# A change to a kernel

A Trainium2 kernel in raw Bass. Each change is traced through the code before it is run; then its result is given, and at the end why.

## The inputs

From the reference program:

~~~python
D_MODEL = 1024
BATCH = 1
SEQ = 1024
DEPTH = 1
BRANCH_WIDTH = D_MODEL // 2
N_BRANCHES = 4
CHUNK = 64
CONV_WIDTH = 4
NORM_EPS = 1e-6
HGRN_HEADS = 4
HGRN_EXPAND = BRANCH_WIDTH // HGRN_HEADS
HGRN_FDIM = HGRN_HEADS * HGRN_EXPAND
HGRN_VDIM = BRANCH_WIDTH
HGRN_VHEAD = HGRN_VDIM // HGRN_HEADS
SSD_DINNER = BRANCH_WIDTH
SSD_HEADDIM = 64
SSD_HEADS = SSD_DINNER // SSD_HEADDIM
SSD_GROUPS = 2
SSD_HPG = SSD_HEADS // SSD_GROUPS
SSD_STATE = 64
SSD_CONV_DIM = SSD_DINNER + 2 * SSD_GROUPS * SSD_STATE
GLA_HEADS = 4
GLA_KDIM = BRANCH_WIDTH // 2
GLA_VDIM = BRANCH_WIDTH
GLA_HEAD_K = GLA_KDIM // GLA_HEADS
GLA_HEAD_V = GLA_VDIM // GLA_HEADS
GLA_GATE_RANK = 16
GLA_GATE_NORMALIZER = 16.0
LRU_WIDTH = BRANCH_WIDTH
LRU_BLOCKS = 8
LRU_BLOCK = LRU_WIDTH // LRU_BLOCKS
LRU_C = 8.0
D_FF = ((8 * D_MODEL // 3 + 255) // 256) * 256
D_IN = sum(IN_SPLITS)
F32 = jnp.float32
_first_inputs = first_inputs
_narrow_inputs = first_inputs
DEPTH_2 = 2
D_HEAD = 64
GRID_W = 64
def setup_inputs(seed=0):
    out = dict(first_inputs(seed))
    for name, value in second_inputs(seed + 1).items():
        if name != "x":
            out[name + "_2"] = value
    return out
def setup_inputs(seed=0):
    import zlib
    import numpy as np
    out = dict(_drawn_inputs(seed))
    spreads = {}
    factors = {'gla_gate_b': 3.336,
     'lru_ba': 8.0,
     'lru_bx': 5.877,
     'norm_e_2': 3.571,
     'gq_a_2': 8.0,
     'gk_a_2': 8.0,
     'rpb_a_2': 4.7,
     'gq_b_2': 8.0,
     'gk_b_2': 8.0,
     'g_cq_2': 8.0,
     'g_ckv_2': 7.996,
     'gq_c_2': 8.0,
     'gk_c_2': 8.0,
     'gq_d_2': 21.64,
     'lam_q1_2': 16.159,
     'lam_k1_2': 34.712,
     'lam_k2_2': 42.564,
     'gk_d_2': 8.0,
     'g_sub_d_2': 8.0}
    for name, (base, spread) in spreads.items():
        noise = np.random.default_rng([zlib.crc32(name.encode()), seed]).standard_normal(out[name].shape)
        drawn = base * np.exp(spread * noise) if base else spread * noise
        out[name] = __import__('jax').numpy.asarray(drawn.astype(out[name].dtype))
    for name, factor in factors.items():
        out[name] = (out[name] * factor).astype(out[name].dtype)
    return out
~~~

## The kernel

This version passes the check below. Parts that the changes do not touch are left out, as marked.

~~~python
from contextlib import ExitStack
import math
import numpy as np
import concourse.bass as bass
from concourse import mybir
F32 = mybir.dt.float32
F32R = mybir.dt.float32r
I32 = mybir.dt.int32
ALU = mybir.AluOpType
ACT = mybir.ActivationFunctionType
AX = mybir.AxisListType
P = 128
D = 1024
L = 1024
KD = D // P
# ... lines 16 to 20 left out
LX, LG, MG = 4888, 5400, 5912
# ... lines 22 to 29 left out
PC = {}
# ... lines 31 to 36 left out
    PC[_name] = _at
    _at += _n
NPAR = _at
# ... lines 40 to 45 left out
def build(nc, a):
    with ExitStack() as ctx:
# ... lines 48 to 53 left out
        XH = sb("XH", [P, KD, L], F32R)
        XL = nc.alloc_sbuf_tensor_at("XL", [P, KD, L], F32R, offset=h_at)
        AR = sb("AR", [P, 29, L])
        w_at = room()
        WR = sb("WR", [P, 4, 8, P])
        WH = sb("WH", [P, 4, 8, P], F32R)
        WL = nc.alloc_sbuf_tensor_at("WL", [P, 4, 8, P], F32R, offset=w_at)
        CST = sb("CST", [P, NCST])
        MSK = sb("MSK", [P, NLEV + 1, P], I32)
        PAR = sb("PAR", [P, NPAR])
        SM = sb("SM", [P, 40])
        PS = [ctx.enter_context(nc.psum_tensor(f"ps{i}", [P, L], F32)) for i in range(4)]
        def sem(name):
            return ctx.enter_context(nc.semaphore(name))
        s_cst_in = sem("cst_in")
        s_dve_step = sem("dve_step")
        s_act_step = sem("act_step")
        s_nsq = sem("nsq")
# ... lines 72 to 78 stand in the diff
        h_in = [sem(f"h_in{k}") for k in range(KD)]
        s_conv = sem("conv")
# ... lines 81 to 93 left out
        s_ys = sem("ys")
# ... lines 95 to 104 left out
        s_bd_zero = sem("bd_zero")
        s_bd_in = sem("bd_in")
# ... lines 107 to 109 left out
        s_lsp_in = sem("lsp_in")
# ... lines 111 to 126 left out
        s_lamv = sem("lamv")
        filled = [ctx.enter_context(nc.semaphore(f"filled{i}")) for i in range(4)]
        freed = [ctx.enter_context(nc.semaphore(f"freed{i}")) for i in range(4)]
        w_in = [ctx.enter_context(nc.semaphore(f"w_in{i}")) for i in range(4)]
        def A(i):
            return AR[:, i, :]
        def par(name, j=0, p=P):
            c = PC[name] + j
            return PAR[0:p, c:c + 1]
# ... lines 136 to 146 left out
        splits = []
        nw = [0]
        nsplit = [0]
        def bank(name):
            return J[name] % 4
# ... lines 152 to 157 stand in the diff
            return i - (i > 2)
# ... lines 159 to 174 left out
        win, wbr, wout, wfi, wfo = a["w_in"][0], a["w_branch"][0], a["w_out"][0], a["w_ffn_in"][0], a["w_ffn_out"][0]
        wie, woe, wio, woo = a["w_in_e_2"][0], a["w_out_e_2"][0], a["w_in_o_2"][0], a["w_out_o_2"][0]
        wcq, wckv = a["w_cq_b_2"][0], a["w_ckv_b_2"][0]
        def cols(w, c0, m=P, k0=0, nk=8):
            return w[k0 * P:(k0 + nk) * P, c0:c0 + m].rearrange("(k p) c -> p k c", p=P)
        @block.tensor
        def _(pe):
# ... lines 182 to 187 left out
            def weight(src, n, m=P, kp=P, nk=8, dup=False):
                w = nw[0]
                nw[0] += 1
                loads.append((src, n, m, kp, nk, dup))
                return w
            def gemm(name, src, rhs, m=P, kp=P, nk=8, dup=False):
# ... lines 194 to 197 left out
                for h in range(2):
                    for k in range(nk):
# ... lines 200 to 205 stand in the diff
                w = weight(src, n, m, P, 8, dup)
                splits.append(("weight", w, m))
                nsplit[0] += 1
# ... lines 209 to 223 stand in the diff
                for t in range(NT):
                    mm = pe.transpose(pt[:, t * P:t * P + P], src[:, t * P:t * P + P], IDENT)
                mm.then_inc(filled[n % 4], 1)
            def reduce_job(name, mat, srcs, m=P):
                pt, n = opn(name)
                pe.wait_ge(freed[n % 4], n // 4)
                for h in range(2):
                    for i, s in enumerate(srcs):
# ... lines 232 to 234 left out
            def norm(i):
                pe.wait_ge(s_sumsq, (i + 1) * (KD - 1))
                reduce_job(("norm", i), cm("o1024"), [A(28)])
# ... lines 238 to 326 left out
            def gla_q(u):
                xgemm(("q", u), cols(win, HQ + u * P if u < 4 else GQ + (u - 4) * P))
            def gla_k(u):
                xgemm(("k", u), cols(win, HF + u * P if u < 4 else GK + (u - 4) * P))
            gla_q(0)
            gla_k(0)
            for u in range(6):
# ... lines 334 to 342 stand in the diff
                    w = u - 4
# ... lines 344 to 350 left out
                for l in range(-1, NLEV):
# ... lines 352 to 362 left out
                    for kind, hh in FILL[nh].get(l, ()):
                        if kind == "g":
                            xgemm(("g", u, hh), cols(win, gc[hh]))
                        elif kind == "v":
                            xgemm(("v", u, hh), cols(win, vc[hh]))
# ... lines 368 to 370 left out
                pe.wait_ge(s_kdec, u + 1)
# ... lines 372 to 377 stand in the diff
                    pe.wait_ge(freed[bank(("vt", u, hh))], turn(("vt", u, hh)))
# ... lines 379 to 384 left out
                                       vtok[hh][:, c], start=True, stop=True)
# ... lines 386 to 391 stand in the diff
                    am = [A(23), A(12)][hh]
# ... lines 393 to 399 left out
                            mm = pe.matmul(pt[:, c], A(19)[r, c], A(16)[r, c], start=False, stop=True)
# ... lines 401 to 408 stand in the diff
                pe.wait_ge(s_conv, 6 + f + 1)
                pe.wait_ge(s_bd_in, 64)
                for i, nm in enumerate(("lr", "li")):
                    pt, n = opn((nm, f))
# ... lines 413 to 419 stand in the diff
            pe.wait_ge(s_ys, 16)
            def run(name, iters, jobs, first=None, norm=None):
# ... lines 422 to 427 left out
                for k, (ws, _) in enumerate(jobs):
# ... lines 429 to 441 stand in the diff
                with pe.Fori(0, iters) as i:
                    w, ns = w0, ns0
                    for k, (ws, rhs) in enumerate(jobs):
                        n = n0 + k
                        pe.wait_ge(freed[n % 4], i * (nj // 4) + n // 4)
                        pt = PS[n % 4]
# ... lines 448 to 461 stand in the diff
                        tot = sum(nk for _, nk in ws)
                        at = 0
                        for src, nk in ws:
                            pe.wait_ge(w_in[w % 4], i * (nwt // 4 * 16) + 16 * (w // 4 + 1))
                            for h in range(2):
                                for kk in range(nk):
                                    c = at + kk
                                    if first and k == 0 and h == 0:
                                        first(c)
# ... lines 471 to 477 left out
            for b in range(4):
                jobs.append(([(lambda i, b=b: (win, MG + b * D, i, 1, 0), 8)], None))
                jobs.append(([(lambda i, b=b: (wbr[b], 0, i, 1, 0), 4)], lambda k, b=b: A(4 * b + k)))
            run("merge", KD, jobs)
            def proj(name, w, rhs, chunks, first):
# ... lines 483 to 720 left out
        def _(sp):
# ... lines 722 to 745 left out
            for e in loads:
                if e[0] == "run":
                    _, iters, nj, body = e
# ... lines 749 to 781 left out
        def _(act):
            done = {}
            def tick(sem):
                done[sem.name] = done.get(sem.name, 0) + 1
                return done[sem.name]
            reloads = [1]
            def square(i, k):
# ... lines 789 to 792 left out
                if i != 2:
                    act.dma_start(a["spill"][k], H[:, k, :]).then_inc(s_spilled, 16)
            def rms(i):
                act.wait_ge(filled[bank(("norm", i))], turn(("norm", i)))
                act.activation(A(25), PS[bank(("norm", i))][:, :], ACT.Sqrt, bias=epsc)\
                    .then_inc(freed[bank(("norm", i))], 1)
                act.wait_ge(freed[bank(("norm", i))], turn(("norm", i)))
                if i != 2:
                    for k in range(KD):
                        act.wait_ge(s_normed, i * KD + k + 1)
                        act.activation(XH[:, k, :], A(26 + k % 3), ACT.Copy).then_inc(s_xhi, 1)
                        act.wait_ge(s_xhi, tick(s_xhi))
            def reload():
                act.wait_ge(s_spilled, 16 * KD * reloads[0])
# ... lines 807 to 816 left out
            for k in range(KD):
                act.wait_ge(filled[bank(("x", k))], turn(("x", k)))
                act.activation(H[:, k, :], PS[bank(("x", k))][:, :], ACT.Copy)\
# ... lines 820 to 823 left out
            act.activation(SM[0:8, 0:1], par("alog", 0, 8), ACT.Exp).then_inc(s_nega, 1)
            act.wait_ge(s_nega, tick(s_nega))
            def ssd_silu(k):
                act.wait_ge(s_conv, k + 1)
                act.activation(A(8 + k), A(8 + k), ACT.Silu).then_inc(s_ssd_silu, 1)
                act.wait_ge(s_ssd_silu, tick(s_ssd_silu))
            for k in range(6):
# ... lines 831 to 837 stand in the diff
                act.wait_ge(freed[bank(("sx", k))], turn(("sx", k)))
# ... lines 839 to 844 left out
            act.activation(A(1)[0:8, :], A(0)[0:8, :], ACT.Abs).then_inc(s_act_step, 1)
            act.wait_ge(s_act_step, tick(s_act_step))
            act.activation(A(1)[0:8, :], A(1)[0:8, :], ACT.Exp, scale=-1.0).then_inc(s_act_step, 1)
            act.wait_ge(s_act_step, tick(s_act_step))
# ... lines 849 to 857 left out
            act.activation(A(27)[:, 256:384], A(27)[:, 256:384], ACT.Exp).then_inc(s_dec_ready, 1)
# ... lines 859 to 868 left out
            def ssd_head(h):
# ... lines 870 to 872 left out
                act.activation(A(26), PS[bank(("seg", h))][:, :], ACT.Exp).then_inc(s_ea, 1)
                act.wait_ge(s_ea, tick(s_ea))
                act.wait_ge(s_segm, h + 1)
                act.activation(A(25), A(25), ACT.Exp).then_inc(s_lmat, 1)
                act.wait_ge(s_lmat, tick(s_lmat))
            for fz in range(4):
# ... lines 879 to 881 left out
                if fz == 2:
                    act.wait_ge(s_ys, 2)
                act.activation(A(12 + 2 * (fz % 2)), A(8 + fz), ACT.Square).then_inc(s_ysq, 1)
                act.wait_ge(s_ysq, tick(s_ysq))
                if fz % 2:
                    g = fz // 2
                    act.wait_ge(filled[bank(("yn", g))], turn(("yn", g)))
# ... lines 889 to 894 stand in the diff
                               scale=1.0 if u < 4 else 0.125).then_inc(freed[bank(("q", u))], 1)
                act.wait_ge(freed[bank(("q", u))], turn(("q", u)))
            def gla_k(u):
                act.wait_ge(filled[bank(("k", u))], turn(("k", u)))
                t = PS[bank(("k", u))]
                if u < 4:
                    act.activation(A(17), t[:, :], ACT.Sigmoid, scale=-1.0).then_inc(s_act_step, 1)
                    act.wait_ge(s_act_step, tick(s_act_step))
                    act.activation(A(18), t[:, :], ACT.Copy)\
                        .then_inc(freed[bank(("k", u))], 1)
                else:
                    act.activation(A(17), t[:, :], ACT.Copy)\
                        .then_inc(freed[bank(("k", u))], 1)
                act.wait_ge(freed[bank(("k", u))], turn(("k", u)))
            act.wait_ge(s_ys, 4)
            gla_q(0)
            gla_k(0)
            for u in range(6):
                nh = 1 if u < 4 else 2
                if u == 4:
                    act.wait_ge(filled[bank(("glr",))], turn(("glr",)))
# ... lines 916 to 925 stand in the diff
                        .then_inc(freed[bank(("gz", u))], 1)
                    act.wait_ge(freed[bank(("gz", u))], turn(("gz", u)))
                act.activation(A(19), A(18), ACT.Abs).then_inc(s_act_step, 1)
                act.wait_ge(s_act_step, tick(s_act_step))
                act.activation(A(19), A(19), ACT.Exp, scale=-1.0).then_inc(s_act_step, 1)
                act.wait_ge(s_act_step, tick(s_act_step))
                act.activation(A(19), A(19), ACT.Ln, bias=1.0).then_inc(s_lnr, 1)
                act.wait_ge(s_lnr, tick(s_lnr))
                for l in range(NLEV):
                    act.wait_ge(s_expo, u * NLEV + l + 1)
                    act.activation(A(XLEV[l % 3]), A(XLEV[l % 3]), ACT.Exp).then_inc(s_expd, 1)
                    act.wait_ge(s_expd, tick(s_expd))
                    for kind, hh in FILL[nh].get(l - 2, ()):
                        name = (kind, u, hh)
                        act.wait_ge(s_ys, 4 + u if u < 4 else 8 + 2 * (u - 4))
                        act.wait_ge(filled[bank(name)], turn(name))
                        dst = {"g": [A(26), A(14)], "v": [A(24), A(24)], "vt": [A(25), A(13)]}[kind][hh]
                        act.activation(dst, PS[bank(name)][:, :], ACT.Silu if kind == "g" else ACT.Copy)\
# ... lines 944 to 946 left out
                act.activation(A(15), A(15), ACT.Exp).then_inc(s_dec_exp, 1)
                act.wait_ge(s_dec_exp, tick(s_dec_exp))
                act.activation(A(18), A(20), ACT.Exp).then_inc(s_dec_exp, 1)
                act.wait_ge(s_dec_exp, tick(s_dec_exp))
                act.wait_ge(filled[bank(("kdt", u))], turn(("kdt", u)))
# ... lines 952 to 957 stand in the diff
                    act.wait_ge(filled[bank(("o", u, hh))], turn(("o", u, hh)))
                    t = PS[bank(("o", u, hh))]
                    act.activation(A(24), t[:, :], ACT.Copy).then_inc(s_act_step, 1)
                    act.wait_ge(s_act_step, tick(s_act_step))
# ... lines 962 to 1002 stand in the diff
                act.wait_ge(s_ys, 12 + k)
# ... lines 1004 to 1011 left out
                act.wait_ge(s_lamv, 1)
                act.activation(A(21), A(18), ACT.Tanh, scale=SM[:, 8 + k:9 + k]).then_inc(s_lru_q, 1)
                act.wait_ge(s_lru_q, tick(s_lru_q))
                act.activation(A(18), A(18), ACT.Exp, scale=SM[:, 12 + k:13 + k]).then_inc(s_lru_q, 1)
                act.wait_ge(s_lru_q, tick(s_lru_q))
                act.wait_ge(s_lru_b, k + 1)
                act.activation(A(21), A(21), ACT.Sqrt, scale=2.0).then_inc(s_lru_q, 1)
                act.wait_ge(s_lru_q, tick(s_lru_q))
                if k < 3:
                    lru_gate(k + 1)
# ... lines 1022 to 1030 left out
            act.wait_ge(s_ys, 16)
# ... lines 1032 to 1035 left out
            act.wait_ge(filled[n % 4], n // 4 + 1)
# ... lines 1037 to 1043 stand in the diff
                    if not isinstance(i, int):
# ... lines 1045 to 1054 left out
            for k in range(KD):
# ... lines 1056 to 1062 stand in the diff
                    act.wait_ge(s_hn_done, cnt["hn"])
                act.wait_ge(filled[bank(name)], turn(name))
                t = PS[bank(name)]
                act.activation(dst[0:m, :], t[0:m, :], ACT.Copy).then_inc(s_act_step, 1)
                act.wait_ge(s_act_step, tick(s_act_step))
# ... lines 1068 to 1077 left out
            def to_sbuf(name):
                act.wait_ge(filled[bank(name)], turn(name))
                act.activation(A(27), PS[bank(name)][:, :], ACT.Copy).then_inc(freed[bank(name)], 1)
                act.wait_ge(freed[bank(name)], turn(name))
            def to_tokens(name, dst):
                act.wait_ge(filled[bank(name)], turn(name))
                act.activation(dst, PS[bank(name)][:, :], ACT.Copy).then_inc(freed[bank(name)], 1)
# ... lines 1085 to 1253 left out
            def att_d():
                base = cnt["unit"]
                for s, _ in enumerate(attend("D", 32, 0.125)):
# ... lines 1257 to 1273 left out
            weave(att_b(), chain(16, prep_b(1), prep_b(2), prep_b(3)))
# ... lines 1275 to 1281 stand in the diff
            act.wait_ge(freed[bank(("lam",))], turn(("lam",)))
# ... lines 1283 to 1289 left out
            for t in range(NT):
                act.wait_ge(filled[bank(("out", t))], turn(("out", t)))
                act.activation(A(16 + t), PS[bank(("out", t))][:, :], ACT.Copy)\
# ... lines 1293 to 1297 left out
        def _(v):
            done = {}
            def tick(sem):
                done[sem.name] = done.get(sem.name, 0) + 1
                return done[sem.name]
            def TT(o, x, y, op):
                return v.tensor_tensor(o, x, y, op)
            def TS(o, x, s1, s2=None, op0=ALU.mult, op1=None):
                if op1 is None:
                    return v.tensor_scalar(o, x, s1, None, op0)
                return v.tensor_scalar(o, x, s1, s2, op0, op1)
            def STT(o, x, s, y, op0, op1):
                return v.scalar_tensor_tensor(out=o, in0=x, scalar=s, in1=y, op0=op0, op1=op1)
            def add_square(i, k):
                v.wait_ge(s_nsq, i * KD + k + 1)
                TT(A(28), A(28), A(26 + k % 2), ALU.add).then_inc(s_sumsq, 1)
                v.wait_ge(s_sumsq, tick(s_sumsq))
            def norm(i, w, then=None):
# ... lines 1316 to 1331 stand in the diff
                    v.wait_ge(h_in[k], 16 * ["wout", "ffn_out", "wout_e"].index(name) + 16)
                    v.wait_ge(filled[n % 4], n // 4 + 1)
                    TT(H[:, k, :], H[:, k, :], PS[n % 4][:, :], ALU.add).then_inc(freed[n % 4], 1)
# ... lines 1335 to 1338 left out
            def conv(src, dst, w, nf, fi, b):
                TS(dst, src, par(w, 3 * nf + fi), par(b, fi), ALU.mult, ALU.add).then_inc(s_dve_step, 1)
                v.wait_ge(s_dve_step, tick(s_dve_step))
                for s in (1, 2, 3):
                    STT(dst[:, s:L], src[:, 0:L - s], par(w, (3 - s) * nf + fi), dst[:, s:L], ALU.mult, ALU.add).then_inc((s_conv if s == 3 else s_dve_step), 1)
                    v.wait_ge((s_conv if s == 3 else s_dve_step), tick((s_conv if s == 3 else s_dve_step)))
            for k in range(1, KD):
                add_square(0, k)
            norm(0, "nmix")
            v.wait_ge(s_nega, 1)
            TS(SM[0:8, 1:2], SM[0:8, 0:1], -1.0).then_inc(s_dve_step, 1)
# ... lines 1350 to 1354 left out
            STT(A(0)[0:8, :], A(0)[0:8, :], 0.0, A(1)[0:8, :], ALU.max, ALU.add).then_inc(s_dve_step, 1)
            v.wait_ge(s_dve_step, tick(s_dve_step))
            TS(A(2)[0:8, :], A(0)[0:8, :], SM[0:8, 1:2]).then_inc(s_dt_done, 1)
# ... lines 1358 to 1367 left out
            TT(T27[:, 256:320], T27[:, 192:256], T27[:, 128:192], ALU.subtract).then_inc(s_dve_step, 1)
# ... lines 1369 to 1395 left out
            for j in range(4):
                v.wait_ge(filled[bank(("sU", j))], turn(("sU", j)))
                t = PS[bank(("sU", j))]
                for i in range(2 if j < 3 else 1):
# ... lines 1400 to 1409 left out
                    TT(sst[:, c + 1, :], sst[:, c + 1, :], t[:, i * 512:i * 512 + 512], ALU.add).then_inc(s_ssd_state, 1)
# ... lines 1411 to 1415 left out
            def ssd_head(h):
# ... lines 1417 to 1423 left out
                TT(tt(A(25)), tt(A(25)), neg, ALU.add).then_inc(s_segm, 1)
# ... lines 1425 to 1429 left out
                TT(A(21 + h % 2), A(25), A(15 + h // 4), ALU.mult).then_inc(s_dve_step, 1)
                v.wait_ge(s_dve_step, tick(s_dve_step))
                TT(A(23 + h % 2), A(26), A(13), ALU.mult).then_inc(s_mc, 1)
                v.wait_ge(s_mc, tick(s_mc))
            for k in range(4):
# ... lines 1435 to 1437 left out
                STT(A(8 + k), A(8 + k), par("sd", k), PS[bank(("y", k))][:, :], ALU.mult, ALU.add)\
                    .then_inc(freed[bank(("y", k))], 1)
                v.wait_ge(freed[bank(("y", k))], turn(("y", k)))
                TT(A(8 + k), A(8 + k), A(4 + k), ALU.mult).then_inc(s_yz, 1)
                v.wait_ge(s_yz, tick(s_yz))
                if k % 2:
                    g = k // 2
                    v.wait_ge(freed[bank(("yn", g))], turn(("yn", g)))
                    v.reciprocal(A(28), A(28)).then_inc(s_dve_step, 1)
                    v.wait_ge(s_dve_step, tick(s_dve_step))
# ... lines 1448 to 1453 stand in the diff
                nh = 1 if u < 4 else 2
# ... lines 1455 to 1458 left out
                STT(A(18), A(18), 0.0, A(19), ALU.min, ALU.subtract).then_inc(s_dve_step, 1)
                v.wait_ge(s_dve_step, tick(s_dve_step))
                if nh == 2:
                    TS(A(18), A(18), 1.0 / 16.0).then_inc(s_dve_step, 1)
                    v.wait_ge(s_dve_step, tick(s_dve_step))
                for t in range(NT):
                    c = slice(t * P, t * P + P)
                    v.tensor_tensor_scan(A(20)[:, c], CST[:, CONE:CONE + 1].to_broadcast([P, P]), A(18)[:, c],
                                            0.0, ALU.mult, ALU.add).then_inc(s_dve_step, 1)
# ... lines 1468 to 1471 left out
                def expo(l):
# ... lines 1473 to 1476 left out
                    TT(x[:, :, 0, :], mid, b[:, :, 0, :], ALU.subtract).then_inc(s_dve_step, 1)
                    v.wait_ge(s_dve_step, tick(s_dve_step))
                    TT(x[:, :, 1, :], b[:, :, 1, :], mid, ALU.subtract).then_inc(s_expo, 1)
# ... lines 1480 to 1490 left out
                for l in range(NLEV):
# ... lines 1492 to 1497 left out
                    TT(x[:, :, 0, :], x[:, :, 0, :], halves(A(17), l)[:, :, 0, :], ALU.mult).then_inc(s_dve_step, 1)
                    v.wait_ge(s_dve_step, tick(s_dve_step))
                    TT(x[:, :, 1, :], x[:, :, 1, :], halves(A(16), l)[:, :, 1, :], ALU.mult).then_inc(s_xlev, 1)
# ... lines 1501 to 1503 left out
                TT(tt(A(15)), b[:, :, P - 1:P].to_broadcast([P, NT, P]), b, ALU.subtract).then_inc(s_qdec, 1)
# ... lines 1505 to 1507 left out
                TT(A(15), A(15), A(17), ALU.mult).then_inc(s_kdec, 1)
# ... lines 1509 to 1514 stand in the diff
                v.tensor_copy(s[:, P:2 * P], t[:, 0:P]).then_inc(s_dve_step, 1)
                v.wait_ge(s_dve_step, tick(s_dve_step))
                for c in range(1, NT - 1):
                    el = A(18)[:, c * P + P - 1:c * P + P]
                    STT(s[:, (c + 1) * P:(c + 2) * P], s[:, c * P:c * P + P], el, t[:, c * P:c * P + P],
                           ALU.mult, ALU.add).then_inc((s_g_state if c == NT - 2 else s_dve_step), 1)
                    v.wait_ge((s_g_state if c == NT - 2 else s_dve_step), tick((s_g_state if c == NT - 2 else s_dve_step)))
                v.tensor_copy(SM[:, 2:3], t[:, 0:1])\
                    .then_inc(freed[bank(("U", u))], 1)
                v.wait_ge(freed[bank(("U", u))], turn(("U", u)))
                for hh in range(nh):
                    v.wait_ge(freed[bank(("on", u, hh))], turn(("on", u, hh)))
                    v.reciprocal(A(22), A(22)).then_inc(s_dve_step, 1)
                    v.wait_ge(s_dve_step, tick(s_dve_step))
                    STT(A(24), A(24), par("hnw" if u < 4 else "gnw"), A(22), ALU.mult, ALU.mult).then_inc(s_dve_step, 1)
                    v.wait_ge(s_dve_step, tick(s_dve_step))
# ... lines 1531 to 1568 stand in the diff
                    lru_conv(k + 1)
                v.wait_ge(s_lru_q, 3 * k + 2)
                TS(A(22), A(21), 1.0, None, ALU.add).then_inc(s_dve_step, 1)
                v.wait_ge(s_dve_step, tick(s_dve_step))
                v.reciprocal(A(22), A(22)).then_inc(s_dve_step, 1)
# ... lines 1574 to 1587 stand in the diff
                dst = AR[:, bass.ds(i + 16, 1), :]
                for b in range(4):
# ... lines 1590 to 1596 left out
                    if b:
                        v.tensor_tensor(dst, dst, o, ALU.add).then_inc(s_merge_add, 1)
                        v.wait_ge(s_merge_add, i * 3 + b)
            residual_norm("wout", 1)
            norm(1, "nffn")
# ... lines 1602 to 1613 left out
            TT(SM[0:64, 30:31], PAR[0:64, PC["lq1"]:PC["lq1"] + 1], PAR[0:64, PC["lk1"]:PC["lk1"] + 1], ALU.mult).then_inc(s_dve_step, 1)
            v.wait_ge(s_dve_step, tick(s_dve_step))
            TT(SM[0:64, 31:32], PAR[0:64, PC["lq2"]:PC["lq2"] + 1], PAR[0:64, PC["lk2"]:PC["lk2"] + 1], ALU.mult).then_inc(s_lam_e, 1)
            v.wait_ge(s_lam_e, tick(s_lam_e))
            def hn(x, g, m=P):
                v.wait_ge(freed[bank(("hn", cnt["hn"]))], turn(("hn", cnt["hn"])))
                cnt["hn"] += 1
                v.reciprocal(A(23)[0:m, :], A(23)[0:m, :]).then_inc(s_dve_step, 1)
# ... lines 1622 to 1843 left out
            v.wait_ge(freed[bank(("lam",))], turn(("lam",)))
            TT(SM[:, 29:30], SM[:, 33:34], SM[:, 32:33], ALU.subtract).then_inc(s_dve_step, 1)
            v.wait_ge(s_dve_step, tick(s_dve_step))
            TS(SM[:, 29:30], SM[:, 29:30], -LAM_INIT, None, ALU.add).then_inc(s_dve_step, 1)
            v.wait_ge(s_dve_step, tick(s_dve_step))
            TS(SM[:, 28:29], par("gsub"), 1.0 - LAM_INIT).then_inc(s_dve_step, 1)
# ... lines 1850 to 1855 left out
            for k in range(KD):
# ... lines 1857 to 1859 left out
                TT(H[:, k, :], H[:, k, :], PS[n % 4][:, :], ALU.add).then_inc(freed[n % 4], 1)
                v.wait_ge(freed[n % 4], n // 4 + 1)
        @block.gpsimd
        def _(pool):
            done = {}
            def tick(sem):
                done[sem.name] = done.get(sem.name, 0) + 1
                return done[sem.name]
            for e in splits:
                if e[0] == "weight":
                    _, w, m = e
                    hi, lo, full = WH[:, w % 4, :, 0:m], WL[:, w % 4, :, 0:m], WR[:, w % 4, :, 0:m]
# ... lines 1872 to 1874 left out
                    pool.tensor_tensor(lo, full, hi, ALU.subtract).then_inc(s_wsplit, 1)
                    pool.wait_ge(s_wsplit, tick(s_wsplit))
                elif e[0] == "norm":
# ... lines 1878 to 1888 stand in the diff
    cst = np.zeros((P, NCST), np.float32)
# ... lines 1890 to 1933 left out
    part = angles(t, 16, 500000.0)
# ... lines 1935 to 2002 left out
~~~

## The check

Each version is built for the chip and then run in the instruction-level simulator with its race detector on. The run must end, and the outputs must be finite and agree with the reference within bounds. A version can fail by a data race, a semaphore race, a deadlock, NaN or inf, wrong values, a read of memory that it has not written, or a refusal by the build. The simulator fills memory that was never written with NaN and refuses most reads of bytes that still belong to an earlier tile.

## Change 1, to the kernel above

~~~diff
--- before.py
+++ after.py
@@ -72,7 +72,7 @@
         s_sumsq = sem("sumsq")
         s_normed = sem("normed")
         s_xhi = sem("xhi")
-        s_xsplit = sem("xsplit")
+        s_xlo = [sem("xlo_even"), sem("xlo_odd")]
         s_whi = sem("whi")
         s_wsplit = sem("wsplit")
         s_spilled = sem("spilled")
@@ -152,6 +152,7 @@
         def turn(name):
             return J[name] // 4 + 1
         XLEV = [21, 22, 28]
+        LX_RAW, LXC, LX_GATE = [17, 24], [23, 25], [16, 26]
         FILL = {1: {0: [("g", 0)], 2: [("v", 0)], 4: [("vt", 0)]},
                 2: {-1: [("g", 0)], 0: [("g", 1)], 1: [("v", 0)], 2: [("vt", 0), ("v", 1)], 4: [("vt", 1)]}}
         def norm_turn(i):
@@ -200,6 +201,19 @@
                         mm = pe.matmul(pt[0:m, h * 512:h * 512 + 512], WR[0:kp, w % 4, k, 0:m],
                                        rhs(k)[0:kp, h * 512:h * 512 + 512], start=k == 0, stop=k == nk - 1)
                 mm.then_inc(filled[n % 4], 1)
+            def three(pt, slot, m, norm):
+                for h in range(2):
+                    first = norm is not None and h == 0
+                    passes = [(k, WH, XH) for k in range(KD)] + [(k, WL, XH) for k in range(KD)] \
+                        + [(k, WH, XL) for k in range(KD)]
+                    for i, (k, wp, xp) in enumerate(passes):
+                        if first and i < KD:
+                            pe.wait_ge(s_xhi, norm_turn(norm) * KD + k + 1)
+                        if first and xp is XL:
+                            pe.wait_ge(s_xlo[k % 2], norm_turn(norm) * (KD // 2) + k // 2 + 1)
+                        mm = pe.matmul(pt[0:m, h * 512:h * 512 + 512], wp[:, slot, k, 0:m],
+                                       xp[:, k, h * 512:h * 512 + 512], start=i == 0, stop=i == 3 * KD - 1)
+                return mm
             def xgemm(name, src, m=P, dup=False, norm=None):
                 pt, n = opn(name)
                 pe.wait_ge(freed[n % 4], n // 4)
@@ -209,15 +223,7 @@
                 pe.wait_ge(s_wsplit, nsplit[0])
                 if norm is not None:
                     splits.append(("norm", norm))
-                for h in range(2):
-                    for k in range(KD):
-                        if norm is not None and h == 0:
-                            pe.wait_ge(s_xsplit, norm_turn(norm) * KD + k + 1)
-                        for i, (wp, xp) in enumerate(((WH, XH), (WL, XH), (WH, XL))):
-                            mm = pe.matmul(pt[0:m, h * 512:h * 512 + 512], wp[:, w % 4, k, 0:m],
-                                           xp[:, k, h * 512:h * 512 + 512], start=k == 0 and i == 0,
-                                           stop=k == KD - 1 and i == 2)
-                mm.then_inc(filled[n % 4], 1)
+                three(pt, w % 4, m, norm).then_inc(filled[n % 4], 1)
             def transposes(name, src, p=P, m=P):
                 pt, n = opn(name)
                 pe.wait_ge(freed[n % 4], n // 4)
@@ -334,9 +340,6 @@
                 nh = 1 if u < 4 else 2
                 if u == 4:
                     xgemm(("glr",), cols(win, GLR, 16), m=16)
-                if u == 5:
-                    gla_q(u)
-                    gla_k(u)
                 if u < 4:
                     vc, gc = [HI + u * P], [HG + u * P]
                 else:
@@ -372,6 +375,10 @@
                 transposes(("kdt", u), A(15))
                 if u < 4:
                     gla_q(u + 1)
+                elif u == 4:
+                    gla_k(u + 1)
+                else:
+                    xgemm(("lx", 0), cols(win, LX))
                 pe.wait_ge(freed[bank(("kdt", u))], turn(("kdt", u)))
                 vtok = [A(25), A(13)]
                 for hh in range(nh):
@@ -386,6 +393,10 @@
                 mm.then_inc(filled[n % 4], 1)
                 if u < 4:
                     gla_k(u + 1)
+                elif u == 4:
+                    gla_q(u + 1)
+                else:
+                    xgemm(("lg", 0), cols(win, LG))
                 pe.wait_ge(s_a_done, u + 1)
                 pe.wait_ge(s_g_state, u + 1)
                 for hh in range(nh):
@@ -401,8 +412,6 @@
                     mm.then_inc(filled[n % 4], 1)
                     pe.wait_ge(freed[bank(("o", u, hh))], turn(("o", u, hh)))
                     reduce_job(("on", u, hh), cm("o128"), [A(21)])
-            xgemm(("lx", 0), cols(win, LX))
-            xgemm(("lg", 0), cols(win, LG))
             for f in range(4):
                 if f < 3:
                     xgemm(("lx", f + 1), cols(win, LX + (f + 1) * P))
@@ -413,7 +422,7 @@
                     pe.wait_ge(freed[n % 4], n // 4)
                     for h in range(2):
                         mm = pe.matmul(pt[:, h * 512:h * 512 + 512], A(20)[:, (i * 4 + f) * P:(i * 4 + f) * P + P],
-                                       A([17, 25][f % 2])[:, h * 512:h * 512 + 512], start=True, stop=True)
+                                       A(LXC[f % 2])[:, h * 512:h * 512 + 512], start=True, stop=True)
                     mm.then_inc(filled[n % 4], 1)
                 if f < 3:
                     xgemm(("lg", f + 1), cols(win, LG + (f + 1) * P))
@@ -429,13 +438,13 @@
                     for src, nk in ws:
                         body.append((src, n0 + k, nk))
                 loads.append(("run", iters, nj, body))
-                if norm is not None:
-                    splits.append(("norm", norm))
                 ns0 = nsplit[0]
                 per = sum(rhs is None for _, rhs in jobs)
                 if per:
                     splits.extend(("weight", w0 + i * nwt + at, P) for i in range(iters)
                                   for at, (_, rhs) in enumerate(jobs) if rhs is None)
+                    if norm is not None:
+                        splits.insert(len(splits) - per * iters + 2, ("norm", norm))
                 nsplit[0] += per * iters
                 njobs[0] += nj * iters
                 nw[0] += nwt * iters
@@ -448,14 +457,7 @@
                         if rhs is None:
                             ns += 1
                             pe.wait_ge(s_wsplit, i * per + ns)
-                            for h in range(2):
-                                for c in range(KD):
-                                    if norm is not None and k == 0 and h == 0:
-                                        pe.wait_ge(s_xsplit, norm_turn(norm) * KD + c + 1)
-                                    for part, (wp, xp) in enumerate(((WH, XH), (WL, XH), (WH, XL))):
-                                        mm = pe.matmul(pt[:, h * 512:h * 512 + 512], wp[:, w % 4, c, :],
-                                                       xp[:, c, h * 512:h * 512 + 512], start=c == 0 and part == 0,
-                                                       stop=c == KD - 1 and part == 2)
+                            mm = three(pt, w % 4, P, norm if k == 0 else None)
                             w += 1
                             mm.then_inc(filled[n % 4], 1)
                             continue
@@ -831,7 +833,8 @@
                 if k >= 2:
                     act.wait_ge(s_conv, k - 1)
                 if k == 0:
-                    act.wait_ge(s_xsplit, KD)
+                    act.wait_ge(s_xlo[0], 1 * KD // 2)
+                    act.wait_ge(s_xlo[1], 1 * KD // 2)
                 act.wait_ge(filled[bank(("sx", k))], turn(("sx", k)))
                 act.activation(A(25 + k % 2), PS[bank(("sx", k))][:, :], ACT.Copy)\
                     .then_inc(freed[bank(("sx", k))], 1)
@@ -889,6 +892,31 @@
                     act.activation(A(28), PS[bank(("yn", g))][:, :], ACT.Sqrt, bias=epsc)\
                         .then_inc(freed[bank(("yn", g))], 1)
                     act.wait_ge(freed[bank(("yn", g))], turn(("yn", g)))
+            act.activation(SM[:, 4:8], PAR[:, PC["lam"]:PC["lam"] + 4], ACT.Abs).then_inc(s_act_step, 1)
+            act.wait_ge(s_act_step, tick(s_act_step))
+            act.activation(SM[:, 4:8], SM[:, 4:8], ACT.Exp, scale=-1.0).then_inc(s_lsp_in, 1)
+            act.wait_ge(s_lsp_in, tick(s_lsp_in))
+            def lru_x(k):
+                if k >= 2:
+                    act.wait_ge(s_conv, 6 + k - 1)
+                act.wait_ge(filled[bank(("lx", k))], turn(("lx", k)))
+                act.activation(A(LX_RAW[k % 2]), PS[bank(("lx", k))][:, :], ACT.Copy)\
+                    .then_inc(freed[bank(("lx", k))], 1)
+                act.wait_ge(freed[bank(("lx", k))], turn(("lx", k)))
+            def lru_gate(k):
+                if k >= 2:
+                    act.wait_ge(s_ys, 12 + k - 1)
+                act.wait_ge(filled[bank(("lg", k))], turn(("lg", k)))
+                act.activation(A(LX_GATE[k % 2]), PS[bank(("lg", k))][:, :], ACT.Gelu_apprx_tanh)\
+                    .then_inc(freed[bank(("lg", k))], 1)
+                act.wait_ge(freed[bank(("lg", k))], turn(("lg", k)))
+            def block_diagonal():
+                act.wait_ge(s_bd_zero, 1)
+                bd = A(20).rearrange("p (i f c) -> p i f c", i=2, c=P)
+                for i, w in enumerate((a["lru_wa"][0], a["lru_wx"][0])):
+                    wv = w.rearrange("(f two) d e -> two d f e", two=2)
+                    for j in range(2):
+                        act.dma_start(bd[j * 64:j * 64 + 64, i, :, j * 64:j * 64 + 64], wv[j]).then_inc(s_bd_in, 16)
             def gla_q(u):
                 act.wait_ge(filled[bank(("q", u))], turn(("q", u)))
                 act.activation(A(16), PS[bank(("q", u))][:, :], ACT.Silu if u < 4 else ACT.Copy,
@@ -916,10 +944,6 @@
                     act.activation(A(11)[0:16, :], PS[bank(("glr",))][0:16, :], ACT.Copy)\
                         .then_inc(freed[bank(("glr",))], 1)
                     act.wait_ge(freed[bank(("glr",))], turn(("glr",)))
-                if u == 5:
-                    act.wait_ge(s_ys, 10)
-                    gla_q(u)
-                    gla_k(u)
                 if u >= 4:
                     act.wait_ge(filled[bank(("gz", u))], turn(("gz", u)))
                     act.activation(A(18), PS[bank(("gz", u))][:, :], ACT.Identity, bias=par("gb", u - 4))\
@@ -952,6 +976,11 @@
                 act.activation(A(27), PS[bank(("kdt", u))][:, :], ACT.Copy)\
                     .then_inc(freed[bank(("kdt", u))], 1)
                 act.wait_ge(freed[bank(("kdt", u))], turn(("kdt", u)))
+                if u == 4:
+                    gla_k(u + 1)
+                elif u == 5:
+                    lru_x(0)
+                    block_diagonal()
                 for hh in range(nh):
                     if hh:
                         act.wait_ge(s_ys, 8 + 2 * (u - 4) + 1)
@@ -962,41 +991,17 @@
                     act.activation(A(21), t[:, :], ACT.Square)\
                         .then_inc(freed[bank(("o", u, hh))], 1)
                     act.wait_ge(freed[bank(("o", u, hh))], turn(("o", u, hh)))
-                    if u < 4:
+                    if u < 4 or u == 4 and hh:
                         gla_q(u + 1)
+                    elif hh:
+                        lru_gate(0)
                     act.wait_ge(filled[bank(("on", u, hh))], turn(("on", u, hh)))
                     act.activation(A(22), PS[bank(("on", u, hh))][:, :], ACT.Sqrt, bias=epsc)\
                         .then_inc(freed[bank(("on", u, hh))], 1)
                     act.wait_ge(freed[bank(("on", u, hh))], turn(("on", u, hh)))
                     if u < 4:
                         gla_k(u + 1)
-            act.activation(SM[:, 4:8], PAR[:, PC["lam"]:PC["lam"] + 4], ACT.Abs).then_inc(s_act_step, 1)
-            act.wait_ge(s_act_step, tick(s_act_step))
-            act.activation(SM[:, 4:8], SM[:, 4:8], ACT.Exp, scale=-1.0).then_inc(s_lsp_in, 1)
-            act.wait_ge(s_lsp_in, tick(s_lsp_in))
-            act.wait_ge(s_bd_zero, 1)
-            bd = A(20).rearrange("p (i f c) -> p i f c", i=2, c=P)
-            for i, w in enumerate((a["lru_wa"][0], a["lru_wx"][0])):
-                wv = w.rearrange("(f two) d e -> two d f e", two=2)
-                for j in range(2):
-                    act.dma_start(bd[j * 64:j * 64 + 64, i, :, j * 64:j * 64 + 64], wv[j]).then_inc(s_bd_in, 16)
-            def lru_x(k):
-                if k >= 2:
-                    act.wait_ge(s_conv, 6 + k - 1)
-                act.wait_ge(filled[bank(("lx", k))], turn(("lx", k)))
-                act.activation(A([16, 24][k % 2]), PS[bank(("lx", k))][:, :], ACT.Copy)\
-                    .then_inc(freed[bank(("lx", k))], 1)
-                act.wait_ge(freed[bank(("lx", k))], turn(("lx", k)))
-            def lru_gate(k):
-                if k >= 2:
-                    act.wait_ge(s_ys, 12 + k - 1)
-                act.wait_ge(filled[bank(("lg", k))], turn(("lg", k)))
-                act.activation(A([23, 26][k % 2]), PS[bank(("lg", k))][:, :], ACT.Gelu_apprx_tanh)\
-                    .then_inc(freed[bank(("lg", k))], 1)
-                act.wait_ge(freed[bank(("lg", k))], turn(("lg", k)))
             act.wait_ge(s_ys, 12)
-            lru_x(0)
-            lru_gate(0)
             for k in range(4):
                 if k < 3:
                     lru_x(k + 1)
@@ -1037,7 +1042,8 @@
             reload()
             norm_after("wout", 1)
             n1 = J["ffn_in"]
-            act.wait_ge(s_xsplit, 2 * KD)
+            act.wait_ge(s_xlo[0], 2 * KD // 2)
+            act.wait_ge(s_xlo[1], 2 * KD // 2)
             def ffn(i):
                 for j in range(2):
                     ng, nu = n1 + 2 * j, n1 + 2 * j + 1
@@ -1056,7 +1062,8 @@
                 act.wait_ge(s_normed, 2 * KD + k + 1)
                 square(3, k)
             rms(3)
-            act.wait_ge(s_xsplit, 3 * KD)
+            act.wait_ge(s_xlo[0], 3 * KD // 2)
+            act.wait_ge(s_xlo[1], 3 * KD // 2)
             cnt = {"hn": 0, "unit": 0, "s": 0, "vs": 0}
             def raw(name, dst, sq, m=P):
                 if cnt["hn"]:
@@ -1275,7 +1282,8 @@
             act.wait_ge(filled[bank(("gb", 3))], turn(("gb", 3)))
             reload()
             norm_after("wout_e", 4)
-            act.wait_ge(s_xsplit, 4 * KD)
+            act.wait_ge(s_xlo[0], 4 * KD // 2)
+            act.wait_ge(s_xlo[1], 4 * KD // 2)
             act.wait_ge(filled[bank(("lam",))], turn(("lam",)))
             act.activation(SM[:, 32:34], PS[bank(("lam",))][:, 0:2], ACT.Exp)\
                 .then_inc(freed[bank(("lam",))], 1)
@@ -1316,16 +1324,26 @@
                 v.wait_ge(freed[bank(("norm", i))], turn(("norm", i)))
                 v.reciprocal(A(25), A(25)).then_inc(s_dve_step, 1)
                 v.wait_ge(s_dve_step, tick(s_dve_step))
+                def lower(k):
+                    if k == 1:
+                        v.wait_ge(s_spilled, 16 * KD * (norm_turn(i) + 1))
+                    v.wait_ge(s_xhi, norm_turn(i) * KD + k + 1)
+                    TT(XL[:, k, :], A(26 + k % 3), XH[:, k, :], ALU.subtract).then_inc(s_xlo[1], 1)
+                    v.wait_ge(s_xlo[1], tick(s_xlo[1]))
                 for k in range(KD):
-                    if then is None and k >= 3:
-                        v.wait_ge(s_xsplit, norm_turn(i) * KD + k - 2)
+                    if then is None and k >= 3 and k % 2:
+                        v.wait_ge(s_xlo[0], norm_turn(i) * (KD // 2) + (k - 3) // 2 + 1)
                     dst = H[:, k, :] if then is not None else A(26 + k % 3)
                     STT(dst, H[:, k, :], par(w, k), A(25), ALU.mult, ALU.mult).then_inc(s_normed, 1)
                     v.wait_ge(s_normed, tick(s_normed))
                     if then is not None and k >= 2:
                         add_square(then, k - 1)
+                    if then is None and k % 2 == 0 and k:
+                        lower(k - 1)
                 if then is not None:
                     add_square(then, KD - 1)
+                else:
+                    lower(KD - 1)
             def residual_norm(name, i):
                 for k in range(KD):
                     n = J[name] + k
@@ -1448,6 +1466,33 @@
                     for j in (k - 1, k):
                         STT(A(4 + j), A(8 + j), par("snw", j), A(28), ALU.mult, ALU.mult).then_inc(s_ys, 1)
                         v.wait_ge(s_ys, tick(s_ys))
+            v.wait_ge(s_lsp_in, 1)
+            e, z, z2, acc = SM[:, 4:8], SM[:, 8:12], SM[:, 12:16], SM[:, 16:20]
+            TS(z, e, 2.0, None, ALU.add).then_inc(s_dve_step, 1)
+            v.wait_ge(s_dve_step, tick(s_dve_step))
+            v.reciprocal(z, z).then_inc(s_dve_step, 1)
+            v.wait_ge(s_dve_step, tick(s_dve_step))
+            TT(z, z, e, ALU.mult).then_inc(s_dve_step, 1)
+            v.wait_ge(s_dve_step, tick(s_dve_step))
+            TT(z2, z, z, ALU.mult).then_inc(s_dve_step, 1)
+            v.wait_ge(s_dve_step, tick(s_dve_step))
+            TS(acc, z2, 2.0 / 13, 2.0 / 11, ALU.mult, ALU.add).then_inc(s_dve_step, 1)
+            v.wait_ge(s_dve_step, tick(s_dve_step))
+            for o in (9, 7, 5, 3, 1):
+                TT(acc, acc, z2, ALU.mult).then_inc(s_dve_step, 1)
+                v.wait_ge(s_dve_step, tick(s_dve_step))
+                TS(acc, acc, 2.0 / o, None, ALU.add).then_inc(s_dve_step, 1)
+                v.wait_ge(s_dve_step, tick(s_dve_step))
+            TT(acc, acc, z, ALU.mult).then_inc(s_dve_step, 1)
+            v.wait_ge(s_dve_step, tick(s_dve_step))
+            TS(e, PAR[:, PC["lam"]:PC["lam"] + 4], -1.0, 0.0, ALU.mult, ALU.max).then_inc(s_dve_step, 1)
+            v.wait_ge(s_dve_step, tick(s_dve_step))
+            TT(acc, acc, e, ALU.add).then_inc(s_dve_step, 1)
+            v.wait_ge(s_dve_step, tick(s_dve_step))
+            TS(SM[:, 8:12], acc, 8.0).then_inc(s_dve_step, 1)
+            v.wait_ge(s_dve_step, tick(s_dve_step))
+            TS(SM[:, 12:16], acc, -8.0).then_inc(s_lamv, 1)
+            v.wait_ge(s_lamv, tick(s_lamv))
             v.memset(A(23), 0.0).then_inc(s_dve_step, 1)
             v.wait_ge(s_dve_step, tick(s_dve_step))
             for u in range(6):
@@ -1509,6 +1554,9 @@
                 v.wait_ge(s_kdec, tick(s_kdec))
                 TT(A(16), A(16), A(18), ALU.mult).then_inc(s_a_done, 1)
                 v.wait_ge(s_a_done, tick(s_a_done))
+                if u == 5:
+                    v.memset(A(20), 0.0).then_inc(s_bd_zero, 1)
+                    v.wait_ge(s_bd_zero, tick(s_bd_zero))
                 v.wait_ge(filled[bank(("U", u))], turn(("U", u)))
                 t = PS[bank(("U", u))]
                 s = A(19)
@@ -1531,38 +1579,9 @@
                     dst = A(u) if u < 4 else A(8 + 2 * (u - 4) + hh)
                     TT(dst, A(24), [A(26), A(14)][hh], ALU.mult).then_inc(s_ys, 1)
                     v.wait_ge(s_ys, tick(s_ys))
-            v.memset(A(20), 0.0).then_inc(s_bd_zero, 1)
-            v.wait_ge(s_bd_zero, tick(s_bd_zero))
-            v.wait_ge(s_lsp_in, 1)
-            e, z, z2, acc = SM[:, 4:8], SM[:, 8:12], SM[:, 12:16], SM[:, 16:20]
-            TS(z, e, 2.0, None, ALU.add).then_inc(s_dve_step, 1)
-            v.wait_ge(s_dve_step, tick(s_dve_step))
-            v.reciprocal(z, z).then_inc(s_dve_step, 1)
-            v.wait_ge(s_dve_step, tick(s_dve_step))
-            TT(z, z, e, ALU.mult).then_inc(s_dve_step, 1)
-            v.wait_ge(s_dve_step, tick(s_dve_step))
-            TT(z2, z, z, ALU.mult).then_inc(s_dve_step, 1)
-            v.wait_ge(s_dve_step, tick(s_dve_step))
-            TS(acc, z2, 2.0 / 13, 2.0 / 11, ALU.mult, ALU.add).then_inc(s_dve_step, 1)
-            v.wait_ge(s_dve_step, tick(s_dve_step))
-            for o in (9, 7, 5, 3, 1):
-                TT(acc, acc, z2, ALU.mult).then_inc(s_dve_step, 1)
-                v.wait_ge(s_dve_step, tick(s_dve_step))
-                TS(acc, acc, 2.0 / o, None, ALU.add).then_inc(s_dve_step, 1)
-                v.wait_ge(s_dve_step, tick(s_dve_step))
-            TT(acc, acc, z, ALU.mult).then_inc(s_dve_step, 1)
-            v.wait_ge(s_dve_step, tick(s_dve_step))
-            TS(e, PAR[:, PC["lam"]:PC["lam"] + 4], -1.0, 0.0, ALU.mult, ALU.max).then_inc(s_dve_step, 1)
-            v.wait_ge(s_dve_step, tick(s_dve_step))
-            TT(acc, acc, e, ALU.add).then_inc(s_dve_step, 1)
-            v.wait_ge(s_dve_step, tick(s_dve_step))
-            TS(SM[:, 8:12], acc, 8.0).then_inc(s_dve_step, 1)
-            v.wait_ge(s_dve_step, tick(s_dve_step))
-            TS(SM[:, 12:16], acc, -8.0).then_inc(s_lamv, 1)
-            v.wait_ge(s_lamv, tick(s_lamv))
             def lru_conv(k):
                 v.wait_ge(freed[bank(("lx", k))], turn(("lx", k)))
-                conv(A([16, 24][k % 2]), A([17, 25][k % 2]), "lcw", 4, k, "lcb")
+                conv(A(LX_RAW[k % 2]), A(LXC[k % 2]), "lcw", 4, k, "lcb")
             lru_conv(0)
             for k in range(4):
                 if k < 3:
@@ -1574,14 +1593,14 @@
                 v.wait_ge(s_dve_step, tick(s_dve_step))
                 TT(A(21), A(21), A(22), ALU.mult).then_inc(s_lru_b, 1)
                 v.wait_ge(s_lru_b, tick(s_lru_b))
-                TT(A(19), A(19), A([17, 25][k % 2]), ALU.mult).then_inc(s_dve_step, 1)
+                TT(A(19), A(19), A(LXC[k % 2]), ALU.mult).then_inc(s_dve_step, 1)
                 v.wait_ge(s_dve_step, tick(s_dve_step))
                 v.wait_ge(s_lru_q, 3 * k + 3)
                 TT(A(21), A(21), A(19), ALU.mult).then_inc(s_dve_step, 1)
                 v.wait_ge(s_dve_step, tick(s_dve_step))
                 v.tensor_tensor_scan(A(22), A(18), A(21), 0.0, ALU.mult, ALU.add).then_inc(s_dve_step, 1)
                 v.wait_ge(s_dve_step, tick(s_dve_step))
-                TT(A(12 + k), A(22), A([23, 26][k % 2]), ALU.mult).then_inc(s_ys, 1)
+                TT(A(12 + k), A(22), A(LX_GATE[k % 2]), ALU.mult).then_inc(s_ys, 1)
                 v.wait_ge(s_ys, tick(s_ys))
             n0 = J["merge"]
             with v.Fori(0, KD) as i:
@@ -1878,11 +1897,11 @@
                     i = e[1]
                     t = norm_turn(i)
                     pool.wait_ge(s_spilled, 16 * KD * (t + 1))
-                    for k in range(KD):
+                    for k in range(0, KD, 2):
                         pool.wait_ge(s_xhi, t * KD + k + 1)
                         pool.tensor_tensor(XL[:, k, :], A(26 + k % 3), XH[:, k, :], ALU.subtract)\
-                            .then_inc(s_xsplit, 1)
-                        pool.wait_ge(s_xsplit, tick(s_xsplit))
+                            .then_inc(s_xlo[0], 1)
+                        pool.wait_ge(s_xlo[0], tick(s_xlo[0]))
 def rotation(ang):
     return np.cos(ang).astype(np.float32), np.sin(ang).astype(np.float32)
 def constants():
~~~

### Trace

1. The hunks in order.
   - `s_xsplit` becomes `s_xlo[0]` (even k) and `s_xlo[1]` (odd k).
   - `LX_RAW=[17,24]`, `LXC=[23,25]` and `LX_GATE=[16,26]` are named.
   - `three` runs WH·XH for all k, then WL·XH, then WH·XL. `xgemm` and `run` call it.
   - PE order: k5 and q5 move into u=4; lx0 and lg0 move into u=5.
   - `run` puts the norm split after two weight splits.
   - ACT: waits on both `s_xlo`; the lam Abs/Exp moves ahead of GLA; `lru_x`, `lru_gate` and `block_diagonal` are defined early; the u=5 block with `s_ys` 10 goes; evacuations move.
   - DVE: `lower` computes odd XL; the softplus chain moves ahead of GLA; the memset of A(20) moves into u=5; LRU buffers are renamed.
   - Pool: XL only for even k.

2. Does `three` accumulate correctly? Each half h writes 512 fp32, one 2 KiB bank. Passes i=0..23: `start` at i=0, `stop` at i=23. k runs 0..7 in each third with (WH,XH), (WL,XH), (WH,XL), the same 24 products as before. No other group opens in that bank in between, so the single `start` is right. In half 1 no waits are needed, because half 0 came earlier on the same engine.

3. Do the norm waits match the increments? Take t=0. XH waits need `s_xhi` 1..8, which ACT ticks after each copy. XL waits: k=0 needs `s_xlo[0]`≥1, k=1 `s_xlo[1]`≥1, k=6 ≥4, k=7 ≥4. Pool loops k=0,2,4,6, four ticks per norm; DVE calls lower(1), lower(3), lower(5) at k=2,4,6 and lower(7) after the loop, four ticks. For t=3, k=7: 12+3+1=16, the ACT value `4 * KD // 2`. Each semaphore has one incrementing engine.

4. Can DVE overwrite A(26+k%3) too soon? At k=3 DVE waits `s_xlo[0]`≥1, Pool's k=0. At k=5 it waits for 2 (k=2), at k=7 for 3 (k=4). At k=4 the earlier reader is lower(1), run and waited at k=2; at k=6 it is lower(3), run at k=4. ACT's read of the old slot is covered, since Pool and `lower` both wait `s_xhi` for that same k. Every trip closes.

5. XL lies at `h_at`, evidently over H. Does `lower` destroy H before its use? `lower(1)` waits `s_spilled` for all eight spills; STT k has read H[:,k] before lower(k), with `v.wait_ge(s_normed, tick(s_normed))` between. XL[:,k] covers only its own H[:,k], so STT k+1 reads undamaged bytes. Later reloads are ordered behind PE's consumption of XL, which waited on both semaphores.

6. Is there a cycle through DVE's new waits? lower(1) at k=2 needs ACT's copy of k=1, which needs only `s_normed` of k=1. Pool reaches the norm entry after one weight (`xgemm`) or two (`run`). Those reuse slots of weights four earlier, whose matmuls do not depend on this norm. The SP lines that gate the loads are left out. `splits.insert(len(splits) - per * iters + 2, ...)` falls after weights 0 and 1; PE's job 0 needs only weight 0. `s_wsplit` counts weights alone, so the insertion shifts no count.

7. Is the DVE subtraction legal? Both inputs and the output are SBUF, all on partitions 0–127, so both start in the same quadrant. The types are those of Pool's identical instruction; the Trainium skill does not state a special float32r rule for a VectorE output.

8. PSUM ring in u=4. Let kdt be job n: k5 n+1, U n+2, q5 n+3, o0 n+4, on0 n+5, o1 n+6, on1 n+7. ACT drains kdt, k5, o0, on0, o1, q5, on1; DVE frees U. on0 needs k5 freed: drained before o0. o1 needs U freed by DVE. on1 needs q5 freed: ACT drains q5 after freeing o1 and before waiting for on1, and PE waits only for o1 ahead of on1. No cycle. In u=5, lx0 and lg0 take the places of k5 and q5 with matching drains. The job count is unchanged.

9. Moved writes to A(17) and A(16). gla_k(5) and lru_x(0) write A(17) after kdt is filled. PE waited `s_kdec` before kdt, and DVE's last printed read `TT(A(15), A(15), A(17))` ticks it; PE's level matmuls came earlier and complete in order. gla_q(5) and lru_gate(0) write A(16) after o(u,1) is filled, the last PE read; DVE's product ticked `s_a_done`, waited by PE before o. Both are ordered.

10. The removed `act.wait_ge(s_ys, 10)`: what did it protect? ACT next writes A(18) and A(19) for u=5. A(18) was read by DVE's state loop, ending in `s_g_state`, on which PE waits before o. A(19) is read by PE in o; ACT has waited o(4,1). The DVE tail still open reads A(22), A(24), A(14), not those two. Evacuations of g/v keep their own `s_ys` wait of 8+2=10, and XLEV exponentials wait `s_expo` from DVE, behind its tail. The removal is covered.

11. A(20) memset in u=5. DVE's own reads of the cumulative gate precede it. ACT reads A(20) for `activation(A(18), A(20), ACT.Exp)`; DVE then multiplies by A(18). The wait for that, somewhere in lines 1505–1507, is left out, yet the printed product needs it. ACT's `block_diagonal` waits `s_bd_zero` 1, whose producer depends on nothing ACT issues later: U and o come after. PE still waits `s_bd_in` 64 before reading A(20).

12. Renamed LRU buffers. conv(0) reads A(17), written before `freed` of lx0, and writes A(23) after DVE's tick 12, when PE has finished o(5,0), which read A(23). conv(1) writes A(25), likewise done. lru_x(1) and lru_gate(1) write A(24) and A(26) after `s_ys` 12. lru_x(2) reuses A(17) after `s_conv` 7; lru_gate(2) reuses A(16) after `s_ys` 13. conv(2) writes A(23) after DVE passed `s_lru_q` for k=0, which follows PE's gate matmuls. Final k is the same parity pattern.

13. Moved softplus. ACT writes SM[:,4:8] and ticks `s_lsp_in`; DVE waits 1 and later ticks `s_lamv`. GLA's printed SM use is column 2, apart from 4–19. SSD's printed use is columns 0 and 1; left-out lines are not judged. ACT reaches the producer after its last yn, which needs nothing later from DVE.

14. Weighing: no printed line shows an unordered access, a missed count or a cycle. The riskiest new access is ACT writing A(17) while unit 5 is unfinished; the `s_kdec` wait before kdt closes it. Next is the split XL production, closed by the odd-k wait and DVE's own order. The forecast is a pass, with residual risk in the unseen SP and DVE waits.

Verdict before the run: it passes the check (chance of passing: 84 in 100).

### Result

The version passed the check.

## Why change 1 passed

A near version failed with a data race:

~~~text
RaceCondition: Single-core race (core 0)
WRITE(AR) without proper synchronization with prior op READ(AR) which is DVE instruction #531, but this WRITE is only synchronized with DVE instructions through #528.
Prior Instruction I-17932 : DVE TensorTensor wait:S[dve_step]>=259 out=[dt.float32@AR_set+11264:[[29696, 128], [1, 1024]]] in=[dt.float32@AR_set+24576:[[29696, 128], [1, 1024]], dt.float32@AR_set+14336:[[29696, 128], [1, 1024]]] op=AluOpType.mult  update:S[ys]++1
[cut]
~~~

From that version to this one:

~~~diff
--- before.py
+++ after.py
@@ -1002,4 +1002,5 @@
                     if u < 4:
                         gla_k(u + 1)
+            act.wait_ge(s_ys, 12)
             for k in range(4):
                 if k < 3:
~~~

The easiest place to break is the hand-over of A(24) from the last GLA unit to the LRU convolution inputs. In unit 5 with `hh` 1, DVE runs `TT(dst, A(24), [A(26), A(14)][hh], ALU.mult)`, which gives `s_ys` its twelfth tick. ACT then reaches `lru_x(1)`, whose `A(LX_RAW[k % 2])` is A(24), since `LX_RAW` is [17, 24]. That evacuation otherwise waits only for its PSUM bank. `act.wait_ge(s_ys, 12)` keeps the write behind the read.

The near version lacks only that line. Its message names a DVE multiply reading AR+24576 and AR+14336 and writing AR+11264: 24·1024, 14·1024 and 11·1024, so A(24), A(14) and A(11), the `hh` 1 product. The writer is cut from the message; ACT's `lru_x(1)` is likely. "Only through #528" fits ACT's last such wait, `8 + 2 * (u - 4) + 1` = 11, met by the `hh` 0 product three DVE instructions before #531.

The rule comes from the message: a write must be ordered after an earlier read on another engine. `lru_x(0)` and `lru_gate(0)` may precede the wait because A(17) and A(16) had their last readers behind `s_kdec`, `s_a_done` and the filled `o` bank.

On a chip. No chip run of this version is shown, and a pass in the simulator leaves that open.

The trace in hindsight. Step 12 decided it: "lru_x(1) and lru_gate(1) write A(24) and A(26) after `s_ys` 12" names the very wait whose removal fails. Step 14 ranks another place, A(17), as riskiest, and closes it soundly with `s_kdec`. Steps 5, 6, 11 and 13 rested partly on left-out lines: the XL and H placement, the SP loads, the lines before the A(15) product, and further SM use. The pass settles those doubts for the simulator, including the build's acceptance of the DVE subtraction in step 7.

To carry over. When evacuations for the next phase are moved ahead of a phase-end wait, list for each one the buffer it writes and its last reader on another engine; those whose reader is the final DVE product, here A(24), must stay behind the wait.
